# A change to a kernel

A Trainium2 kernel in raw Bass for eight cores. Each change is traced through the code before it is run; then its result is given, and at the end why.

## The inputs

From the reference program:

~~~python
D_MODEL = 1024
BATCH = 1
SEQ = 1024
DEPTH = 1
CHUNK = 64
LEFT_CHUNKS = 8
BAND = (LEFT_CHUNKS + 1) * CHUNK
REL_CLIP = 128
REL_TABLE = CHUNK + REL_CLIP
RWKV_HEAD_DIM = 64
RWKV_WIDTH = D_MODEL
RWKV_HEADS = RWKV_WIDTH // RWKV_HEAD_DIM
DECAY_LORA = 64
ICLR_LORA = 64
GATE_LORA = 160
RWKV_IN = 3 * RWKV_WIDTH + DECAY_LORA + ICLR_LORA + GATE_LORA
ATT_HEAD_DIM = 64
ATT_WIDTH = D_MODEL
ATT_HEADS = ATT_WIDTH // ATT_HEAD_DIM
IN_WIDTH = RWKV_IN + 3 * ATT_WIDTH + 2 * D_MODEL
MEM_TOKENS = 256
MEM_HEADS = 4
MEM_WIDTH = D_MODEL // 2
MEM_HEAD_DIM = MEM_WIDTH // MEM_HEADS
FFN_HIDDEN = ((8 * D_MODEL) // 3 + 255) // 256 * 256
NORM_EPS = 1e-6
GROUP_NORM_EPS = 64e-5
MASK_VALUE = -1e30
kernel_name = "hybrid_rwkv7_chunkattn_gated_block"
_drawn_inputs = setup_inputs
def setup_inputs(seed: int = 0) -> dict:
    key = jax.random.key(seed)
    ks = iter(jax.random.split(key, 48))
    def nrm(shape, scale):
        return jax.random.normal(next(ks), shape, jnp.float32) * scale
    def gain(width=D_MODEL):
        return 1.0 + nrm((DEPTH, width), 0.02)
    L = DEPTH
    return {
        "x": nrm((BATCH, SEQ, D_MODEL), 1.0),
        "mem": nrm((BATCH, MEM_TOKENS, D_MODEL), 1.0),
        "g_pre_mix": gain(),
        "g_post_mix": gain(),
        "w_in": nrm((L, D_MODEL, IN_WIDTH), D_MODEL ** -0.5),
        "shift_mix": jax.random.uniform(next(ks), (L, RWKV_IN), jnp.float32),
        "decay_base": jax.random.uniform(next(ks), (L, RWKV_WIDTH), jnp.float32, -6.0, -1.0),
        "decay_up": nrm((L, DECAY_LORA, RWKV_WIDTH), DECAY_LORA ** -0.5),
        "iclr_base": nrm((L, RWKV_WIDTH), 0.5),
        "iclr_up": nrm((L, ICLR_LORA, RWKV_WIDTH), ICLR_LORA ** -0.5),
        "gate_up": nrm((L, GATE_LORA, RWKV_WIDTH), GATE_LORA ** -0.5),
        "key_norm_scale": 0.85 + nrm((L, RWKV_WIDTH), 0.02),
        "key_iclr_scale": 1.0 + nrm((L, RWKV_WIDTH), 0.02),
        "bonus_scale": nrm((L, RWKV_HEADS, RWKV_HEAD_DIM), 0.1),
        "lnx_w": gain(RWKV_WIDTH),
        "lnx_b": nrm((L, RWKV_WIDTH), 0.02),
        "rel_bias": nrm((L, ATT_HEADS, REL_TABLE), 0.1),
        "w_branch_a": nrm((L, RWKV_WIDTH, D_MODEL), RWKV_WIDTH ** -0.5),
        "w_branch_b": nrm((L, ATT_WIDTH, D_MODEL), ATT_WIDTH ** -0.5),
        "w_out": nrm((L, D_MODEL, D_MODEL), D_MODEL ** -0.5),
        "g_pre_cross": gain(),
        "g_post_cross": gain(),
        "g_mem": gain(),
        "w_q_mem": nrm((L, D_MODEL, MEM_WIDTH), D_MODEL ** -0.5),
        "w_kv_mem": nrm((L, D_MODEL, 2 * MEM_WIDTH), D_MODEL ** -0.5),
        "w_o_mem": nrm((L, MEM_WIDTH, D_MODEL), MEM_WIDTH ** -0.5),
        "g_pre_ffn": gain(),
        "g_post_ffn": gain(),
        "w_ffn_in": nrm((L, D_MODEL, 2 * FFN_HIDDEN), D_MODEL ** -0.5),
        "w_ffn_out": nrm((L, FFN_HIDDEN, D_MODEL), FFN_HIDDEN ** -0.5),
    }
def setup_inputs(seed=0):
    import zlib
    import numpy as np
    out = dict(_drawn_inputs(seed))
    spreads = {}
    factors = {'g_post_mix': 3.771,
     'key_norm_scale': 3.572,
     'key_iclr_scale': 3.351,
     'lnx_w': 3.913,
     'lnx_b': 3.724,
     'rel_bias': 5.006,
     'g_pre_cross': 4.537,
     'g_post_cross': 12.656,
     'g_mem': 2.949,
     'g_pre_ffn': 3.923,
     'g_post_ffn': 26.455}
    for name, (base, spread) in spreads.items():
        noise = np.random.default_rng([zlib.crc32(name.encode()), seed]).standard_normal(out[name].shape)
        drawn = base * np.exp(spread * noise) if base else spread * noise
        out[name] = __import__('jax').numpy.asarray(drawn.astype(out[name].dtype))
    for name, factor in factors.items():
        out[name] = (out[name] * factor).astype(out[name].dtype)
    return out
~~~

## The kernel

This version passes the check below. Parts that the changes do not touch are left out, as marked.

~~~python
from contextlib import ExitStack
import numpy as np
import concourse.bass as bass
from concourse import mybir
F32 = mybir.dt.float32
F32R = mybir.dt.float32r
ALU = mybir.AluOpType
ACT = mybir.ActivationFunctionType
AX = mybir.AxisListType
P = 128
CORES = 8
D = 1024
SEQ = 1024
KT = D // P
NT = SEQ // P
HALF = 512
PAIRS = D // P
C = 64
NC = SEQ // C
OWN = SEQ - P
N = 64
GRP = NT // 2
NB = 2 * NT
# ... lines 24 to 31 left out
MH = 4
# ... lines 33 to 56 left out
PAIR_BLOCKS = ("k", "v", "ak", "av", "r", "aq")
WHOLE_BLOCKS = ("r", "aq")
LORA_BLOCKS = 3
BLOCK_ORDER = [(name, i) for i in range(PAIRS) for name in PAIR_BLOCKS]
BLOCK_ORDER[1:1] = [("l0", 0)]
BLOCK_ORDER += [(f"{name}{h}", PAIRS) for name in ("mk", "mv") for h in range(MH)]
BLOCK_ORDER += [("l1", PAIRS), ("l2", PAIRS)]
BLOCKS = len(BLOCK_ORDER)
SPLIT_BLOCKS = [(name, i) for name, i in BLOCK_ORDER if name not in WHOLE_BLOCKS]
SPLIT_NAMES = {name for name, _ in SPLIT_BLOCKS}
RAWS, SPLITS = 2, 2
SQRT_SET, SIGMOID_SET, EXP_SET, SILU_SET = "sqrt_and_others", "sigmoid_and_others", "natural_log_exp_and_others", "silu_and_others"
# ... lines 69 to 77 stand in the diff
PE_NEXT.update({12: ["r"], 13: ["aq"]})
PE_NEXT.update({14 + n: [f"av{n}"] for n in range(4)})
PE_UP, PE_UP_FIRST = {5: ["up0"], 6: ["up1"], 8: ["kk"]}, {4: ["l0"], 6: ["up0"], 7: ["up1"], 8: ["kk"]}
PE_MEMORY = {8: ["mT0", "mT1"], 10: ["mk0", "mk1"], 11: ["mk2", "mk3"], 12: ["mv0", "mv1"], 13: ["mv2", "mv3"], 15: ["mV0"], 16: ["mV1"], 17: ["l1", "l2"]}
PE_GATES = {n: [f"ga{2 * n}", f"ga{2 * n + 1}"] for n in range(4)}
PE_GATES.update({4 + n: [f"gb{2 * n}", f"gb{2 * n + 1}"] for n in range(4)})
PE_LAST = {n: [f"wb{n}"] for n in range(3)}
PE_LAST.update({3 + n: [f"wb{2 * n + 3}", f"wb{2 * n + 4}"] for n in range(4)})
PE_LAST.update({7 + n: [f"wb{11 + n}"] for n in range(5)})
# ... lines 87 to 94 stand in the diff
PLACES.update({name: ["0", ONE] for name in ("av", "l0")})
PLACES["sc"] = [U_, "0", ONE]
LATE_SPLITS = [SPLIT_BLOCKS.index((name, PAIRS)) for name in ("mk0", "mk1")]
INVERSE_OPS = 2 * B32 + 1
ITERATIONS = PAIRS + 2
def product_of(name):
    product = name.rstrip("0123456789")
    if product in PARTS:
# ... lines 103 to 109 stand in the diff
    if i < PAIRS:
        found = found + (PE_UP if i else PE_UP_FIRST).get(slot, [])
    if i == PAIRS:
        found = found + PE_MEMORY.get(slot, [])
    state = PE_STATE.get(slot, []) if after else []
# ... lines 115 to 121 stand in the diff
        for slot in range(SLOTS):
            for name in steps_at(i, slot):
                product, _, last = product_of(name)
                if last:
                    for place in PLACES[product]:
                        at[place] = at.get(place, 0) + 1
                        counts[place, product, i] = at[place]
    return counts
class Env:
    def __init__(self, nc, ctx):
        self.nc, self.ctx = nc, ctx
    def sb(self, name, shape, dt=F32, ctx=None):
        return (ctx or self.ctx).enter_context(self.nc.sbuf_tensor(name, shape, dt))
    def sem(self, *names):
        found = [self.ctx.enter_context(self.nc.semaphore(n)) for n in names]
        return found if len(found) > 1 else found[0]
def hybrid_block(nc, a, out):
    with ExitStack() as ctx:
# ... lines 140 to 152 left out
        e.psum = ctx.enter_context(nc.psum_tensor("banks", [P, 8 * HALF], F32))
        e.ps = [e.psum[:, b * HALF:(b + 1) * HALF] for b in range(8)]
        e.bias_d = nc.dram_tensor("bias_scratch", (2 * PAIRS, P, BAND), F32, kind="Internal").ap()
        e.const_in, e.ext_out, e.bias_out = e.sem("const_in", "ext_out", "bias_out")
        with ExitStack() as mix:
# ... lines 158 to 162 left out
            e.w_in = [e.sem(f"w_in{s}") for s in range(RAWS)]
            e.w_high, e.w_low = e.sem("w_high", "w_low")
# ... lines 165 to 170 left out
def norm_phase(e):
    nc, d = e.nc, e.d
    with ExitStack() as ctx:
        xb = e.sb("x_tok", [P, NT, D], ctx=ctx)
        junk = e.sb("squares", [P, D], ctx=ctx)
        st = e.sb("stats", [P, 2, NT], ctx=ctx)
        ext = e.sb("ext", [2 * PAIRS, EXT], ctx=ctx)
        x_in = [e.sem(f"x_in{i}") for i in range(NT)]
        par_in, rel_in, squared, ms_made, sd_made, rs_made, x_normed, transposed, hi_made, lo_made, ext_made = e.sem(
            "par_in", "rel_in", "squared", "ms_made", "sd_made", "rs_made", "x_normed", "transposed", "hi_made", "lo_made", "ext_made")
        bank = lambda kt: e.ps[kt % 8]
# ... lines 182 to 217 left out
        def _(vec):
            def scales(g):
# ... lines 220 to 224 left out
                for i in range(4 * g, 4 * g + 4):
                    nc.vector.tensor_scalar(xb[:, i], xb[:, i], st[:, 0, i:i + 1], None, ALU.mult).then_inc(x_normed, 1)
            scales(0)
            vec.wait_ge(rel_in, 16)
            nc.vector.tensor_copy(ext[:, 0:511], ext[:, 511:512].broadcast_to([2 * PAIRS, 511])).then_inc(ext_made, 1)
# ... lines 230 to 268 left out
    done = sum(n for at, n in LEVELS_AT.items() if at < slot)
    return range(done, done + LEVELS_AT.get(slot, 0))
def mix_phase(e, mix):
    nc, d = e.nc, e.d
    sb = lambda name, shape, dt=F32: e.sb(name, shape, dt, mix)
    counts = count_products()
# ... lines 275 to 284 left out
    lam = sb("chunk_decay", [P, 3, NC])
    Km, Qm, Vm = (sb(n, [P, NT, P]) for n in ("kt_tok", "kq_tok", "v_tok"))
    A32, AT = (sb(n, [P, NB, B32]) for n in ("a_blocks", "a_below"))
    X32 = A32
    T, Bs, FA = (sb(n, [P, NB, C]) for n in ("inverse", "b_lower", "f_rows"))
    A_lane = sb("a_lanes", [P, B32, B32])
    T_lane = sb("inverse_lanes", [P, B32, B32 // 2])
    W_lane = sb("lane_products", [P, max((B32 - 1 - s) * (s // 2 + 1) for s in range(B32))])
# ... lines 293 to 299 stand in the diff
    Bm = pr[:].rearrange("p j c -> p (j c)")[:, 0:SEQ].rearrange("p (t m) -> p t m", m=P)
    wide = lambda t: (t if isinstance(t, bass.AP) else t[:]).rearrange("p n k -> p (n k)")
    pT = [wide(T)[:, 0:BAND], wide(FA)[:, 0:BAND]]
    vtm = sb("att_v_tok", [P, BANDT, P])
    qT = sb("att_q", [P, P])
    top, less_top, sums, parts = (sb(n, [P, 2]) for n in ("att_max", "att_less_max", "att_sums", "att_parts"))
# ... lines 306 to 309 left out
    many = lambda ap, n: ap.rearrange("p (a t) -> p a t", a=1).broadcast_to([P, n, ap.shape[1]])
    each = lambda ap, n: ap.rearrange("p (c t) -> p c t", t=1).broadcast_to([P, ap.shape[1], n])
    by_chunk = lambda ap: ap.rearrange("p (c t) -> p c t", t=C)
# ... lines 313 to 317 left out
    rows = [slice(0, N), slice(N, P)]
# ... lines 319 to 321 left out
    chunk = lambda t, c: t[:, c * C:(c + 1) * C]
    BANKS_OF = {"0": [6], ONE: [7], X_: [4, 5], T_: [0, 1], U_: [2, 3]}
    banks_of = lambda name: [e.ps[b] for place in PLACES[name] for b in BANKS_OF[place]]
    one_of = lambda name: banks_of(name)[0]
    def two_of(name):
        b = BANKS_OF[PLACES[name][0]][0]
        return e.psum[:, b * HALF:(b + 2) * HALF]
    w_in, w_hi, w_lo = e.w_in, e.w_high, e.w_low
    lup_in, bias_in, mask_in = e.sem("lup_in", "bias_in", "mask_in")
    filled, emptied = ({place: e.sem(f"place{place}_{n}") for place in BANKS_OF} for n in ("filled", "emptied"))
    mem_in, m_sq, m_ms, m_root, m_rs, m_xn, m_hi = e.sem("mem_in", "m_sq", "m_ms", "m_root", "m_rs", "m_xn", "m_high")
    g_in, b_in = ([e.sem(f"{name}_unit{n}_in") for n in range(count)] for name, count in (("gate", GATE_RING), ("b", B_UNITS)))
    g_used = e.sem("gate_units_used")
# ... lines 335 to 347 stand in the diff
    def taken_out(eng, name, i):
        for place in PLACES[name]:
            eng.wait_ge(emptied[place], counts[place, name, i])
    def product_done(eng, name, i):
        place = PLACES[name][-1]
        eng.wait_ge(filled[place], counts[place, name, i])
# ... lines 354 to 378 left out
    def _(sp):
# ... lines 380 to 398 left out
        for b in range(RAWS, BLOCKS):
# ... lines 400 to 404 left out
            before, of = BLOCK_ORDER[b - RAWS]
            if before in WHOLE_BLOCKS:
                product_done(sp, before, of)
            else:
                sp.wait_ge(w_lo, split_of(before, of) + 1)
# ... lines 410 to 417 left out
    def _(pool):
        tt = nc.gpsimd.tensor_tensor
# ... lines 420 to 428 left out
        def next_pair(name, i):
# ... lines 430 to 433 left out
            elif name == "b":
# ... lines 435 to 440 left out
                tt(bt[:], kk, a[:], ALU.mult).then_inc(products, 1)
            elif name == "bt":
                pool.wait_ge(products, made("b", i))
                pool.wait_ge(exps, 4 * i + 4)
                tt(bt[:], bt[:], L[:], ALU.mult).then_inc(products, 1)
            elif name == "kq":
                if i:
                    filled_with(pool, "TQ", i)
                tt(kq[:], kk, dec, ALU.mult).then_inc(products, 1)
            elif name == "kp":
                pool.wait_ge(am_made, i + 1)
                tt(kz[:], kz[:], a[:], ALU.mult).then_inc(products, 1)
            elif name == "kt":
# ... lines 454 to 456 left out
                tt(kt_[:], kz[:], L[:], ALU.mult).then_inc(products, 1)
            elif name == "rt":
                taken_out(pool, "r", i)
                tt(rt[:, i % 2], rz, lam_own[:], ALU.mult).then_inc(products, 1)
        tt(e.h_own[:], e.hi[:, :, OWN - 1:].bitcast(F32), e.lo[:, :, OWN - 1:].bitcast(F32), ALU.add).then_inc(own_made, 1)
# ... lines 462 to 476 left out
    def _(pe):
        mm, tr = nc.tensor.matmul, nc.tensor.transpose
        def project(name, i, kts, spans):
            n = split_of(name, i)
            s = n % SPLITS
            places, banks = PLACES[name], banks_of(name)
            if kts[0] == 0:
                pe.wait_ge(w_lo, n + 1)
            for kt in kts:
                for b, cols in enumerate(spans):
# ... lines 487 to 489 left out
                    last = mm(to, wlo[:, s, kt], e.hi[:, kt, cols], start=False, stop=kt == KT - 1)
                    if kt == KT - 1 and (len(places) > 1 or b == len(spans) - 1):
                        last.then_inc(filled[places[b] if len(places) > 1 else places[0]], 1)
        of_rows = [(c, j, h) for first in (0, 1) for c in range(NT) for j, h in ((0, first), (1, 1 - first))]
        of_quarters = [(c, j, h) for c in range(NT) for j in range(2) for h in range(2)]
        all_but_last = lambda order: [(c, j, h) for c, j, h in order if (c, h) != (NT - 1, 1)]
        crossed = ((0, 0), (1, 1), (0, 1), (1, 0))
        def step(name, i):
            product, first, _ = product_of(name)
            if first:
                for place in PLACES[product]:
                    if counts[place, product, i] > 1:
# ... lines 502 to 507 stand in the diff
                u = part + (PARTS["ga"] if product == "gb" else 0)
                pe.wait_ge(own_made, 1)
                pe.wait_ge(g_in[u % GATE_RING], 16 * (u // GATE_RING + 1))
                for n in range(2):
                    kt = part // 2 * 2 + n
                    last = mm(banks[part % 2], e.h_own[:, kt, 1:], gate_unit(u)[:, n], start=kt == 0, stop=kt == KT - 1)
                last.then_inc(done if part == PARTS[product] - 1 else g_used, 1)
            elif product == "wb":
# ... lines 516 to 518 left out
                last = mm(banks[n % 2], e.yb[:, kt], halves(b_homes[n])[:, part % 2], start=kt == 0, stop=kt == KT - 1)
# ... lines 520 to 526 left out
            elif name in ("r", "aq"):
                pe.wait_ge(own_made, 1)
# ... lines 529 to 564 left out
            elif name == "bon":
                pe.wait_ge(products, made("rk", i - 1))
                mm(banks[0][:, 0:2], rk, ones[:, 0:P:N], start=True, stop=True).then_inc(done, 1)
# ... lines 568 to 572 left out
            elif name == "sc":
# ... lines 574 to 577 left out
                mm(banks[2], qT[down, :], kT[down, 0:HALF], start=True, stop=True).then_inc(filled["0"], 1)
                mm(banks[1][:, 0:P], qT[up, :], kT[up, HALF:BAND], start=True, stop=True).then_inc(filled[U_], 1)
                mm(banks[3][:, 0:P], qT[down, :], kT[down, HALF:BAND], start=True, stop=True).then_inc(filled[ONE], 1)
            elif name in ("pT0", "pT1"):
                pe.wait_ge(probs_normed, 2 * (i - 1) + part + 1)
# ... lines 583 to 585 left out
            elif name == "out":
# ... lines 587 to 589 left out
                for t in range(BANDT):
                    for j in range(2):
                        last = mm(banks[0][rows[j], 0:P], vtm[:, t, rows[j]], tile(pT[j], t), start=t == 0, stop=t == BANDT - 1, skip_group_check=True)
                last.then_inc(done, 1)
            elif name in ("TV", "TB", "TQ", "TK"):
                src = {"TB": bt, "TK": kt_, "TQ": kq, "TV": vz}[name]
                if name == "TV":
                    taken_out(pe, "v", i - 1)
                else:
                    pe.wait_ge(products, made("rt", i - 1))
# ... lines 600 to 612 stand in the diff
                pe.wait_ge(v_kept, i - 1)
                v_pair = tile(e.v_own, i - 2)
                for j, h in crossed:
                    last = mm(banks[j][rows[h], 0:N], Kr[rows[h], j, :], v_pair[rows[h], rows[j]], start=True, stop=False, skip_group_check=True)
                last.then_inc(yv_mm, 1)
# ... lines 618 to 624 stand in the diff
            elif name == "A":
                pe.wait_ge(products, made("kq", i - 1))
                for c in range(NC):
                    for j in range(2):
                        last = one((chunk(banks[j], c // 2)[rows[c % 2]], chunk(bt, c)[rows[j]], chunk(kq, c)[rows[j]]))
                last.then_inc(done, 1)
            elif name == "B":
                pe.wait_ge(products, made("kt", i - 1))
                for c in range(NC):
                    for j in range(2):
                        last = one((chunk(banks[j], c // 2)[rows[c % 2]], chunk(kq, c)[rows[j]], chunk(kt_, c)[rows[j]]))
# ... lines 636 to 675 left out
            elif name == "ownK":
                taken_out(pe, "ownF", i)
                taken_out(pe, "B", i)
                for j, h in crossed:
                    last = one((banks[j][rows[h], 0:C], Bs[rows[h], j * NT + NT - 1], FO[rows[h], j]))
                last.then_inc(done, 1)
            elif name == "ownQ":
                taken_out(pe, "ownF", i)
                taken_out(pe, "TQ", i)
                for j in range(2):
                    for h in range(2):
                        last = one((banks[h][rows[j], 0:C], Qm[rows[h], NT - 1, rows[j]], FO[rows[h], j]))
                last.then_inc(done, 1)
            elif name == "QE":
# ... lines 690 to 702 stand in the diff
        for i in range(ITERATIONS):
            for slot in range(SLOTS):
                for name in steps_at(i, slot):
                    step(name, i)
    @block.scalar
    def _(act):
# ... lines 709 to 726 left out
        def last_pair(name, i):
            part = int(name[-1]) if name[-1].isdigit() else 0
            if name in ("exp0", "exp1"):
                act.wait_ge(top_made, i)
                go(pr[:, part], pr[:, part], ACT.Exp, bias=less_top[:, part:part + 1], accum_out=sums[:, part:part + 1]).then_inc(probs_made, 1)
            elif name in ("scale0", "scale1"):
                act.wait_ge(sums_made, i)
                go(pr[:, part], pr[:, part], ACT.Copy, scale=parts[:, part:part + 1]).then_inc(probs_normed, 1)
            elif name == "avT":
                filled_with(act, name, i)
                go(vtm[:].rearrange("p t m -> p (t m)"), two_of(name)[:, 0:BAND], ACT.Copy).then_inc(emptied[U_], 1)
            elif name in ("pT0", "pT1"):
                filled_with(act, name, i)
                go(pT[part], two_of(name)[:, 0:BAND], ACT.Copy).then_inc(emptied[X_], 1)
            elif name == "out":
                filled_with(act, name, i)
                go(e.yb[:, i - 1, :], one_of(name)[:, 0:P], ACT.Copy).then_inc(emptied[ONE], 1)
            elif name == "bon":
                filled_with(act, name, i)
                go(e.bonus[:, 2 * (i - 1):2 * i], one_of(name)[:, 0:2], ACT.Copy).then_inc(emptied[ONE], 1)
        def scan(name, i):
            place = PLACES[name][0]
            filled_with(act, name, i)
            if name == "A":
                for q in range(BLK):
                    part = slice(q * B32, (q + 1) * B32)
                    at_ = q % PER * B32
                    go(A32[part], by_chunk(two_of(name)[part])[:, :, at_:at_ + B32], ACT.Copy).then_inc(a_copied, 1)
            elif name in ("TV", "TB", "TQ", "TK"):
                dst = {"TB": Bm, "TK": Km, "TQ": Qm, "TV": Vm}[name]
                if name == "TV":
                    go(tile(e.v_own, i - 1), tile(two_of(name), NT - 1), ACT.Copy).then_inc(v_kept, 1)
                go(wide(dst), two_of(name), ACT.Copy).then_inc(emptied[place], 1)
            elif name == "D32":
                for odd in odd_rows:
                    done = go(T[odd, :, 0:B32], by_chunk(two_of(name)[odd])[:, :, 0:B32], ACT.Copy)
                done.then_inc(emptied[place], 1)
            elif name == "F":
                go(wide(FA), two_of(name), ACT.Copy).then_inc(emptied[place], 1)
            elif name == "ownF":
                go(FO[:], by_bank(two_of(name))[:, :, 0:C], ACT.Copy).then_inc(emptied[place], 1)
# ... lines 768 to 847 left out
        def memory(name, i):
# ... lines 849 to 866 left out
            elif name == "scaled":
                act.wait_ge(m_rs, 1)
                for t in range(2):
                    go(mem_tok[t][:], mem_tok[t][:], ACT.Copy, scale=mem_st[:, 4 + t:5 + t]).then_inc(m_xn, 1)
# ... lines 871 to 876 left out
            elif name in ("ga", "gb"):
# ... lines 878 to 881 left out
                go(e.sg[:, ("ga", "gb").index(name)], two_of(name), ACT.Sigmoid).then_inc(emptied[PLACES[name][0]], 1)
            elif name in ("l1", "l2"):
                filled_with(act, name, i)
                go(e.sgate[:, part - 1], one_of(name)[:, P:2 * P], ACT.Copy, scale=om[:, Q_LORA + part:Q_LORA + part + 1]).then_inc(scaled, 1)
                taken_out(act, name, i)
                go(e.sgate[:, part - 1], e.sgate[:, part - 1], ACT.Sigmoid).then_inc(sg_made, 1)
            else:
# ... lines 889 to 891 left out
                go(dst[:, part * n:(part + 1) * n], one_of(name)[:, 0:n], ACT.Copy).then_inc(emptied[PLACES[name][0]], 1)
# ... lines 893 to 913 left out
    def _(vec):
        tt, ts, stt = nc.vector.tensor_tensor, nc.vector.tensor_scalar, nc.vector.scalar_tensor_tensor
        def shift(dst, mix_, name, i):
            src = two_of(name)
            vec.wait_ge(scaled, scaled_to(name, i))
            upper = stt(out=dst[:, HALF:], in0=src[:, HALF - 1:SEQ - 1], scalar=mix_, in1=dst[:, HALF:], op0=ALU.mult, op1=ALU.add)
            if name == "l0":
                upper.then_inc(emptied[ONE], 1)
            stt(out=dst[:, 1:HALF], in0=src[:, 0:HALF - 1], scalar=mix_, in1=dst[:, 1:HALF], op0=ALU.mult, op1=ALU.add).then_inc(emptied[PLACES[name][0]], 1)
        def shift_own(dst, mix_, name, i):
            vec.wait_ge(scaled, scaled_to(name, i))
# ... lines 925 to 934 stand in the diff
                filled_with(vec, name, i)
                for j, place in ((0, U_), (1, "0")):
                    b = BANKS_OF[place][0]
                    nc.vector.tensor_tensor_reduce(out=pr[:, j], in0=e.psum[:, b * HALF:b * HALF + BAND], in1=bias[:, j], scale=1.0, scalar=-3e38, op0=ALU.add, op1=ALU.max,
                                                   accum_out=top[:, j:j + 1]).then_inc(emptied[place], 1)
                vec.wait_ge(emptied[U_], counts[U_, name, i])
                vec.wait_ge(emptied["0"], counts["0", name, i])
                ts(less_top[:], top[:], -1.0, None, ALU.mult).then_inc(emptied[ONE], 1)
                vec.wait_ge(emptied[ONE], counts[ONE, name, i])
                vec.sem_inc(top_made, 1)
            elif name == "sums":
                vec.wait_ge(probs_made, 2 * i)
                nc.vector.reciprocal(parts[:], sums[:]).then_inc(sums_made, 1)
        def next_pair(name, i):
# ... lines 949 to 956 left out
            elif name in ("scan0", "scan1"):
                n = int(name[4])
                taken_out(vec, f"up{n}", i)
                nc.vector.tensor_tensor_scan(L[:, hs[n]], e.consts[:, C_RST:C_RST + HALF], L[:, hs[n]], 0.0, ALU.mult, ALU.add).then_inc(scanned, 1)
            elif name == "kk":
# ... lines 962 to 964 left out
                done.then_inc(emptied[X_], 1)
            elif name == "kk normed":
                vec.wait_ge(root_made, i + 1)
                stt(out=kk, in0=kz[:], scalar=param(i, KNS), in1=kk, op0=ALU.mult, op1=ALU.mult).then_inc(products, 1)
        def memory(name, i):
            part = int(name[-1]) if name[-1].isdigit() else 0
            if name == "mean":
                vec.wait_ge(m_sq, 2)
                ts(mem_st[:, 0:2], mem_st[:, 0:2], 1.0 / D, EPS, ALU.mult, ALU.add).then_inc(m_ms, 1)
# ... lines 974 to 976 left out
            elif name in ("mT0", "mT1"):
# ... lines 978 to 982 left out
                done.then_inc(emptied[PLACES[name][0]], 1)
            elif name in ("l1", "l2"):
                shift_own(e.sgate[:, part - 1], e.par[:, Q_LORA + part:Q_LORA + part + 1], name, i)
        def levels(i, slot):
# ... lines 987 to 989 left out
            for s in cleared_at(slot):
# ... lines 991 to 994 left out
                tt(W, each(A_lane[:, s, s + 1:], pairs), row, ALU.mult).then_inc(inv, 1)
                vec.wait_ge(inv, n + 2 + 2 * s)
                tt(T_lane[:, s + 1:, 0:pairs], T_lane[:, s + 1:, 0:pairs], W, ALU.subtract).then_inc(inv, 1)
        def scan(name, i):
            n = INVERSE_OPS * (i - 1)
            if name == "rk":
                vec.wait_ge(products, made("rt", i - 1))
                stt(out=rk, in0=rz, scalar=param(i - 1, BON), in1=kz[:, OWN:], op0=ALU.mult, op1=ALU.mult).then_inc(products, 1)
            elif name == "A":
                vec.wait_ge(a_copied, BLK * i)
                nc.vector.tensor_copy(AT[:], by_chunk(two_of(name))[:, :, B32:C]).then_inc(emptied[T_], 1)
                by_lane = A32[:].rearrange("p n (j x) -> p j x n", x=1).broadcast_to([P, B32, 2, NB])
                nc.vector.transpose(A_lane[:].rearrange("p j i -> p i j"), by_lane).then_inc(inv, 1)
            elif name == "B":
                filled_with(vec, name, i)
                tt(Bs[:], by_chunk(two_of(name)), many(const(C_LOW, C), NB), ALU.mult).then_inc(emptied[T_], 1)
            elif name == "own":
# ... lines 1012 to 1014 left out
                tt(own[:], src, upto, ALU.mult).then_inc(emptied[X_], 1)
# ... lines 1016 to 1026 left out
            elif name == "X32":
                filled_with(vec, name, i)
                ts(X32[:], by_chunk(two_of(name))[:, :, 0:B32], -1.0, None, ALU.mult).then_inc(emptied[T_], 1)
            elif name == "KE":
                filled_with(vec, name, i)
                taken_out(vec, "TK", i)
                tt(by_head(Km), by_head(Km), two_of(name).rearrange("p (j c k) -> p j c k", j=2, k=N), ALU.subtract).then_inc(emptied[X_], 1)
            elif name == "ownK":
                filled_with(vec, name, i)
                tt(Kr[:], own[:, :, 1], by_bank(two_of(name))[:, :, 0:C], ALU.subtract).then_inc(emptied[U_], 1)
            elif name == "ownQ":
                filled_with(vec, name, i)
                tt(Gr[:], by_bank(rt[:, (i - 1) % 2]), by_bank(two_of(name))[:, :, 0:C], ALU.subtract).then_inc(emptied[T_], 1)
            elif name == "QE":
                filled_with(vec, name, i)
# ... lines 1042 to 1055 stand in the diff
                    if of_scan:
                        scan("transposed", i)
                    for name in of_next:
                        next_pair(name, i)
                    for name in of_scan:
                        scan(name, i)
# ... lines 1062 to 1071 stand in the diff
                for name in of_next:
                    next_pair(name, i)
                if i == PAIRS:
                    for name in VEC_MEMORY.get(slot, ()):
# ... lines 1076 to 1083 stand in the diff
LAST = {name: FIRST[name] + k for name, k in UNITS}
N_UNITS = sum(k for _, k in UNITS)
FFN_UNITS = (FIRST["f0g"], FIRST["fd"])
RING, SPLIT_RING = 9, 4
WHOLE = ("co",)
SPLIT_UNITS = [u for name, k in UNITS if name not in WHOLE for u in range(FIRST[name], FIRST[name] + k)]
WHOLE_UNITS = [u for name, k in UNITS if name in WHOLE for u in range(FIRST[name], FIRST[name] + k)]
def splits_after():
    after = {}
    for k, u in enumerate(SPLIT_UNITS):
# ... lines 1094 to 1102 left out
def tail_phase(e):
    nc, d = e.nc, e.d
    with ExitStack() as ctx:
        sb = lambda name, shape, dt=F32: e.sb(f"tail_{name}", shape, dt, ctx)
# ... lines 1107 to 1119 left out
        st, gst, sm = sb("stats", [P, 16]), sb("group_stats", [P, 4, 2 * PAIRS]), sb("cross_small", [P, 4, MH])
        u_in = [e.sem(f"u_in{s}") for s in range(RING)]
        w_hi, w_lo, bonus_made, y_gated, scaled_b = e.sem("u_high", "u_low", "bonus_made", "y_gated", "scaled_b")
        yT_lo, mT_lo, hT_lo, hidT_lo = e.sem("yT_low", "mT_low", "hT_low", "hidT_low")
        u_done, rows_in, rows_in2, rows_in3, gup_in, x_in, out_done = e.sem("u_done", "rows_in", "rows2_in", "rows3_in", "gup_in", "x_own_in", "out_done")
        n_sq, n_ms, n_root, n_rs, n_scaled, x_made, xn_made = e.sem("n_sq", "n_ms", "n_root", "n_rs", "n_scaled", "residual_made", "xn_made")
        gn, gn_root, gate_mm = e.sem("gn", "gn_root", "gate_mm")
        yT_mm, yT_copied, merged, mT_mm, mT_copied, hT_mm, hT_copied = e.sem("yT_mm", "yT_copied", "merges", "mT_mm", "mT_copied", "hT_mm", "hT_copied")
        q_copied, qT_mm, qT_copied, s_mm, s_max, s_exp, s_norm, pT_mm, pT_copied, o_mm, o_copied = e.sem(
            "q_copied", "qT_mm", "qT_copied", "s_mm", "s_max", "s_exp", "s_norm", "pT_mm", "pT_copied", "o_mm", "o_copied")
        silu, hid_made, hidT_mm, hidT_copied = e.sem("silu_made", "hid_made", "hidT_mm", "hidT_copied")
# ... lines 1131 to 1133 left out
        each = lambda ap, n: ap.rearrange("p (c t) -> p c t", t=1).broadcast_to([P, ap.shape[1], n])
# ... lines 1135 to 1159 left out
        def _(pe):
            mm, tr = nc.tensor.matmul, nc.tensor.transpose
# ... lines 1162 to 1190 left out
            place = lambda n: lambda kt: (ahi[:, n, kt], alo[:, n, kt])
# ... lines 1192 to 1250 left out
        def _(act):
# ... lines 1252 to 1323 left out
            def hidden_T(n):
                of = new_tiles(n)
# ... lines 1326 to 1341 left out
        def _(vec):
            tt, ts, stt = nc.vector.tensor_tensor, nc.vector.tensor_scalar, nc.vector.scalar_tensor_tensor
# ... lines 1344 to 1439 left out
            def hidden_T(n):
                of = new_tiles(n)
# ... lines 1442 to 1457 left out
        def _(pool):
            tt = nc.gpsimd.tensor_tensor
# ... lines 1460 to 1482 left out
    row, pair = np.arange(B32)[:, None], np.arange(B32 // 2)[None, :]
# ... lines 1484 to 1486 left out
    row, col = np.arange(P)[:, None], np.arange(BAND)[None, :]
    seen = (col >= row // CH * CH) & (col < LEFT + (row // CH + 1) * CH) & (core * P + P - BAND + col >= 0)
    return np.where(seen, 0.0, MASKED).astype(np.float32)
def lay_out(i):
# ... lines 1491 to 1495 left out
    aq, ak, av = (blocks_of(cols(base + n * D, D)) for n in range(3))
# ... lines 1497 to 1509 left out
    rows = np.stack([sm[0:D], sm[D:2 * D], sm[2 * D:3 * D], a["decay_base"], a["iclr_base"], a["key_norm_scale"], a["key_iclr_scale"], a["bonus_scale"].reshape(-1)])
# ... lines 1511 to 1525 left out
def kernel(**inputs):
# ... lines 1527 to 1531 left out
    maps = [{**shared, "x_win": np.ascontiguousarray(x_windows[n]), "att_mask": attention_mask(n)} for n in range(CORES)]
# ... lines 1533 to 1538 left out
~~~

## The check

Each version is built for the chip and then run in the instruction-level simulator with its race detector on. The run must end, and the outputs must be finite and agree with the reference within bounds. A version can fail by a data race, a semaphore race, a deadlock, NaN or inf, wrong values, a read of memory that it has not written, or a refusal by the build. The simulator fills memory that was never written with NaN and refuses most reads of bytes that still belong to an earlier tile.

## Change 1, to the kernel above

~~~diff
--- before.py
+++ after.py
@@ -69,9 +69,8 @@
 SLOTS = 18
 PE_SCAN = {0: ["A"], 2: ["B"], 4: ["TV"], 7: ["own"], 9: ["TB"], 10: ["TQ"], 11: ["TK"], 12: ["X32"], 13: ["D32"], 14: ["F", "ownF"], 15: ["KE", "ownK", "ownQ"], 16: ["QE", "H"]}
 PE_ATT = {1: ["sc"], 3: ["avT"], 5: ["pT0"], 6: ["pT1"], 7: ["out"], 8: ["bon"]}
-PE_STATE = {2: ["seq1"], 12: ["yv", "Y"]}
-PE_STATE.update({3 + n: [f"seq{2 * n + 2}", f"seq{2 * n + 3}"] for n in range(4)})
-PE_STATE.update({7 + n: [f"seq{10 + n}"] for n in range(5)})
+PE_STATE = {2: ["h0", "h1", "g1"], 4: ["h2", "g2"], 6: ["h3", "g3"], 8: ["h4"], 10: ["h5"], 12: ["yv", "Y"]}
+TREE = ("h1", "g1", "h2", "g2", "h3", "g3", "h4", "h5")
 PE_NEXT = {n: [f"k{2 * n}", f"k{2 * n + 1}"] for n in range(4)}
 PE_NEXT.update({4 + n: [f"v{2 * n}", f"v{2 * n + 1}"] for n in range(4)})
 PE_NEXT.update({8 + n: [f"ak{n}"] for n in range(4)})
@@ -87,8 +86,8 @@
 PARTS = {"k": 8, "v": 8, "ak": 4, "av": 4, "ga": 8, "gb": 8, "wb": 16}
 GATE_UNITS, GATE_RING, B_UNITS = 16, 4, 8
 ONE, X_, T_, U_ = "1", "X", "T", "U"
-PLACES = {f"seq{n}": ["0"] for n in range(1, 15)}
-PLACES.update({name: [ONE] for name in ("out", "bon", "r", "aq", "l1", "l2", "mk1", "mk3", "mv1", "mv3", "mV0", "mV1")})
+PLACES = {f"h{n}": ["0"] for n in range(1, 6)}
+PLACES.update({name: [ONE] for name in ("g1", "g2", "g3", "out", "bon", "r", "aq", "l1", "l2", "mk1", "mk3", "mv1", "mv3", "mV0", "mV1")})
 PLACES.update({name: [X_] for name in ("k", "pT0", "pT1", "own", "kk", "TB", "TK", "D32", "ownF", "KE", "H", "mT0", "ga", "wb")})
 PLACES.update({name: [T_] for name in ("A", "B", "v", "TQ", "X32", "F", "ownQ", "mT1", "gb")})
 PLACES.update({name: [U_] for name in ("avT", "TV", "up0", "up1", "ak", "Y", "ownK", "QE", "mk0", "mk2", "mv0", "mv2")})
@@ -103,7 +102,9 @@
         return product, name == f"{product}0", name == f"{product}{PARTS[product] - 1}"
     if name == "yv":
         return "Y", True, False
-    return name, name != "Y", True
+    if name == "h0":
+        return "h1", True, False
+    return name, name not in ("Y", "h1"), True
 def steps_at(i, slot):
     scan, after = 1 <= i <= PAIRS, i >= 2
     found = PE_SCAN.get(slot, []) + PE_ATT.get(slot, []) if scan else []
@@ -115,7 +116,7 @@
     filler = (PE_NEXT if i < PAIRS else PE_GATES if i == PAIRS else PE_LAST).get(slot, [])
     if slot > 11:
         return filler + state + found
-    return state[:1] + found + filler[:1] + state[1:] + filler[1:]
+    return state[:1] + found + state[1:] + filler
 def count_products():
     at, counts = {}, {}
     for i in range(ITERATIONS):
@@ -293,7 +294,7 @@
     T32, TT32 = (sb(n, [P, HALF]) for n in ("inverse_blocks", "inverse_blocks_T"))
     own = sb("own_rows", [P, 2, 2, C])
     FO, Kr, Gr = (sb(n, [P, 2, C]) for n in ("own_f_rows", "own_v_rows", "own_state_rows"))
-    GT, H = (sb(n, [P, 2, NT, N]) for n in ("chunk_map", "chunk_add"))
+    GT, H = sb("chunk_map", [P, 2, NT, N]), sb("chunk_add", [P, NT, N])
     st = sb("state", [P, 2, N])
     kT, vT, mask = (sb(n, [P, BAND]) for n in ("att_k", "att_v", "att_mask"))
     pr, bias = (sb(n, [P, 2, BAND]) for n in ("probs", "bias"))
@@ -335,13 +336,14 @@
     om_made, scaled, tanh_made, sg_made = e.sem("om_made", "scaled", "tanh_made", "sg_made")
     scanned, exps, sq_made, ln_made, root_made, am_made, products, dec_set = e.sem("scanned", "exps", "sq_made", "ln_made", "root_made", "am_made", "products", "dec_set")
     a_copied, start_in, inv, t_set, yv_mm = e.sem("a_copied", "inv_start_in", "inverse", "t_set", "yv_mm")
-    bias_masked, top_made, probs_made, sums_made, probs_normed, v_kept, own_made = e.sem(
-        "bias_masked", "top_made", "exp_made", "parts_made", "probs_scaled", "v_kept", "own_made")
+    bias_masked, top_made, probs_made, sums_made, probs_normed, v_kept, own_made, first_maps, odd_mm = e.sem(
+        "bias_masked", "top_made", "exp_made", "parts_made", "probs_scaled", "v_kept", "own_made", "first_maps", "odd_mm")
     made = lambda name, n: len(PRODUCTS) * n + PRODUCTS.index(name) + 1
     block_of = lambda name, i: BLOCK_ORDER.index((name, i))
     split_of = lambda name, i: SPLIT_BLOCKS.index((name, i))
     SCALED = [(name, i) for name, i in BLOCK_ORDER if name in ("l0", "l1", "l2", "k", "v", "r")]
     scaled_to = lambda name, i: SCALED.index((name, i)) + 1
+    SECOND_MAPS, FIRST_MAPS = (1, 3, 5, 6), (2, 4)
     def filled_with(eng, name, i):
         for place in PLACES[name]:
             eng.wait_ge(filled[place], counts[place, name, i])
@@ -502,6 +504,7 @@
                         pe.wait_ge(emptied[place], counts[place, product, i] - 1)
             part = int(name[len(name.rstrip("0123456789")):] or 0)
             one = lambda n: mm(*n, start=True, stop=True, skip_group_check=True)
+            onto = lambda n: mm(*n, start=False, stop=True, skip_group_check=True)
             banks = banks_of(product)
             done = filled[PLACES[product][0]]
             if product in ("ga", "gb"):
@@ -600,13 +603,55 @@
                 for t in range(NT):
                     last = tr(tile(two_of(name), t), tile(src, t), e.ident)
                 last.then_inc(done, 1)
-            elif name[:3] == "seq":
-                c = int(name[3:])
+            elif name == "h0":
+                for c in range(NT - 1):
+                    for j in range(2):
+                        last = mm(chunk(banks[0], c)[rows[j]], Km[rows[1], c, rows[j]], Vm[rows[1], c, rows[j]], start=c == 0, stop=False, skip_group_check=True)
+                last.then_inc(odd_mm, 1)
+            elif name == "h1":
+                taken_out(pe, "H", i - 1)
                 taken_out(pe, "QE", i - 1)
-                taken_out(pe, "H", i - 1)
+                pe.wait_ge(odd_mm, i - 1)
+                for c in range(NT - 1):
+                    for j in range(2):
+                        last = onto((chunk(banks[0], c)[rows[j]], GT[rows[j], 1, c, :], H[rows[j], c, :]))
+                last.then_inc(done, 1)
+            elif name == "g1":
+                pe.wait_ge(first_maps, i - 1)
+                for place, c in enumerate(SECOND_MAPS + FIRST_MAPS):
+                    for j in range(2):
+                        maps = (GT[rows[j], 0, c, :], GT[rows[j], 1, c, :])
+                        last = one((chunk(banks[0], place)[rows[j]], *(maps if c in SECOND_MAPS else maps[::-1])))
+                last.then_inc(done, 1)
+            elif name == "h2":
+                taken_out(pe, "g1", i)
+                for c in (1, 3, 5):
+                    for j in range(2):
+                        last = onto((chunk(banks[0], c)[rows[j]], GT[rows[j], 1, c, :], H[rows[j], c - 1, :]))
+                last.then_inc(done, 1)
+            elif name == "g2":
                 for j in range(2):
-                    state = H[rows[j], 0, 0, :] if c == 1 else st[rows[j], c % 2, :]
-                    last = one((banks[0][rows[j], 0:N], GT[rows[j], c % 2, c // 2, :], state))
+                    one((chunk(banks[0], 0)[rows[j]], GT[rows[j], 1, 2, :], GT[rows[j], 1, 3, :]))
+                    last = one((chunk(banks[0], 1)[rows[j]], GT[rows[j], 1, 5, :], GT[rows[j], 1, 4, :]))
+                last.then_inc(done, 1)
+            elif name == "h3":
+                taken_out(pe, "g2", i)
+                for j in range(2):
+                    onto((chunk(banks[0], 3)[rows[j]], GT[rows[j], 1, 3, :], H[rows[j], 1, :]))
+                    last = onto((chunk(banks[0], 6)[rows[j]], GT[rows[j], 1, 7, :], H[rows[j], 5, :]))
+                last.then_inc(done, 1)
+            elif name == "g3":
+                for j in range(2):
+                    last = one((chunk(banks[0], 0)[rows[j]], GT[rows[j], 1, 5, :], GT[rows[j], 1, 7, :]))
+                last.then_inc(done, 1)
+            elif name == "h4":
+                taken_out(pe, "g3", i)
+                for j in range(2):
+                    last = onto((chunk(banks[0], 6)[rows[j]], GT[rows[j], 1, 1, :], H[rows[j], 3, :]))
+                last.then_inc(done, 1)
+            elif name == "h5":
+                for j in range(2):
+                    last = onto((chunk(banks[0], 7)[rows[j]], GT[rows[j], 0, 7, :], st[rows[j], 0, :]))
                 last.then_inc(done, 1)
             elif name == "yv":
                 taken_out(pe, "ownK", i - 1)
@@ -618,7 +663,7 @@
             elif name == "Y":
                 pe.wait_ge(yv_mm, i - 1)
                 taken_out(pe, "ownQ", i - 1)
-                taken_out(pe, f"seq{NC - 2}", i)
+                taken_out(pe, "h5", i)
                 for j, h in crossed:
                     last = mm(banks[j][rows[h], 0:N], Gr[rows[j], h, :], st[rows[j], h, :], start=False, stop=True, skip_group_check=True)
                 last.then_inc(done, 1)
@@ -690,13 +735,15 @@
                 taken_out(pe, "F", i)
                 taken_out(pe, "TQ", i)
                 for c, j, h in all_but_last(of_quarters):
-                    last = one((chunk(banks[h], c)[rows[j]], Qm[rows[h], c, rows[j]], FA[rows[h], j * NT + c]))
+                    maps = (Qm[rows[h], c, rows[j]], FA[rows[h], j * NT + c])
+                    last = one((chunk(banks[h], c)[rows[j]], *(maps[::-1] if h == 0 and c < NT - 1 else maps)))
                 last.then_inc(done, 1)
             elif name == "H":
                 taken_out(pe, "KE", i)
                 taken_out(pe, "TV", i)
-                for c, j, h in all_but_last(of_quarters):
-                    last = one((chunk(banks[h], c)[rows[j]], Km[rows[h], c, rows[j]], Vm[rows[h], c, rows[j]]))
+                for c in range(NT):
+                    for j in range(2):
+                        last = one((chunk(banks[0], c)[rows[j]], Km[rows[0], c, rows[j]], Vm[rows[0], c, rows[j]]))
                 last.then_inc(done, 1)
             else:
                 raise KeyError(name)
@@ -925,10 +972,28 @@
             first = 0 if name == "r" else P - 1
             stt(out=dst, in0=one_of(name)[:, first:first + P], scalar=mix_, in1=dst, op0=ALU.mult, op1=ALU.add).then_inc(emptied[ONE], 1)
         def state(name, i):
-            c = int(name[3:])
             filled_with(vec, name, i)
-            stt(out=st[:, (c + 1) % 2, :], in0=one_of(name)[:, 0:N], scalar=lam[:, (i - 2) % 3, c:c + 1], in1=H[:, c % 2, c // 2, :],
-                op0=ALU.mult, op1=ALU.add).then_inc(emptied["0"], 1)
+            place = by_chunk(one_of(name))
+            of = lambda first, step, n: each(lam[:, (i - 2) % 3, first:first + step * (n - 1) + 1:step], N)
+            by = lambda c: lam[:, (i - 2) % 3, c:c + 1]
+            if name == "h1":
+                tt(H[:, 0:6:2, :], place[:, 0:6:2], of(1, 4, 3), ALU.mult).then_inc(emptied["0"], 1)
+            elif name == "g1":
+                nc.vector.tensor_copy(GT[:, 1, 1:8:2, :], place[:, 0:4])
+                tt(GT[:, 1, 2:6:2, :], place[:, 4:6], of(5, 4, 2), ALU.mult).then_inc(emptied[ONE], 1)
+            elif name == "g2":
+                nc.vector.tensor_copy(GT[:, 1, 3, :], place[:, 0])
+                ts(GT[:, 1, 5, :], place[:, 1], by(11), None, ALU.mult).then_inc(emptied[ONE], 1)
+            elif name == "h2":
+                tt(H[:, 1:6:4, :], place[:, 1:6:4], of(3, 8, 2), ALU.mult).then_inc(emptied["0"], 1)
+            elif name == "g3":
+                nc.vector.tensor_copy(GT[:, 1, 1, :], place[:, 0]).then_inc(emptied[ONE], 1)
+            elif name == "h3":
+                ts(H[:, 3, :], place[:, 3], by(7), None, ALU.mult).then_inc(emptied["0"], 1)
+            elif name == "h4":
+                ts(st[:, 0, :], place[:, 6], by(13), None, ALU.mult).then_inc(emptied["0"], 1)
+            elif name == "h5":
+                stt(out=st[:, 1, :], in0=place[:, 7], scalar=by(14), in1=H[:, 7, :], op0=ALU.mult, op1=ALU.add).then_inc(emptied["0"], 1)
         def last_pair(name, i):
             if name == "sc":
                 vec.wait_ge(bias_masked, i)
@@ -1042,14 +1107,15 @@
                 tt(GT[:].rearrange("p h c k -> p (h c) k"), many(const(C_EYE, N), NB), by_chunk(two_of(name)), ALU.subtract).then_inc(emptied[U_], 1)
             elif name == "H":
                 filled_with(vec, name, i)
-                scale = lam[:, (i - 1) % 3].rearrange("p (c h k) -> p h c k", h=2, k=1).broadcast_to([P, 2, NT, N])
-                tt(H[:], two_of(name).rearrange("p (h c k) -> p h c k", h=2, k=N), scale, ALU.mult).then_inc(emptied[X_], 1)
+                tt(H[:], by_chunk(one_of(name)), each(lam[:, (i - 1) % 3, 0:NC:2], N), ALU.mult).then_inc(emptied[X_], 1)
+                vec.wait_ge(emptied[U_], counts[U_, "QE", i])
+                tt(GT[:, 0, 1:NT - 1, :], GT[:, 0, 1:NT - 1, :], each(lam[:, (i - 1) % 3, 2:NC - 2:2], N), ALU.mult).then_inc(first_maps, 1)
         ts(om[:], e.par[:], -1.0, 1.0, ALU.mult, ALU.add).then_inc(om_made, 1)
         nc.vector.memset(by_chunk(dec)[:, :, 0], 1.0).then_inc(dec_set, 1)
         vec.wait_ge(om_made, 1)
         for i in range(ITERATIONS):
             for slot in range(SLOTS):
-                states = [name for name in steps_at(i, slot) if name[:3] == "seq"]
+                states = [name for name in TREE if name in steps_at(i, slot)]
                 of_scan = VEC_SCAN.get(slot, ()) if 1 <= i <= PAIRS else ()
                 of_next = (VEC_NEXT if i else VEC_FIRST).get(slot, ()) if i < PAIRS else ()
                 if slot == 12:
@@ -1062,10 +1128,12 @@
                     if i < PAIRS:
                         next_pair("kk normed", i)
                     continue
-                for name in states[:1]:
+                for name in states if slot > 2 else ():
                     state(name, i)
                 for name in of_scan:
                     scan(name, i)
+                for name in states if slot == 2 else ():
+                    state(name, i)
                 if 1 <= i <= PAIRS:
                     for name in VEC_ATT.get(slot, ()):
                         last_pair(name, i)
@@ -1076,8 +1144,6 @@
                         memory(name, i)
                 if 1 <= i <= PAIRS:
                     levels(i, slot)
-                for name in states[1:]:
-                    state(name, i)
 UNITS = [("wa", 8), ("wo", 8), ("cq", 4), ("co", 4)]
 UNITS += [(f"f{n}{s}", 4) for n in range(FFN // FN) for s in "gu"] + [("fd", FFT)]
 FIRST = {name: sum(k for _, k in UNITS[:n]) for n, (name, _) in enumerate(UNITS)}
~~~

### Trace

1. The hunks in order.
 - PE_STATE: fourteen `seq` steps become h0..h5 and g1..g3 at slots 2, 4, 6, 8 and 10.
 - PLACES: h1..h5 go to place "0" (bank 6), g1..g3 to ONE (bank 7).
 - product_of: h0 opens product h1.
 - steps_at: fillers move behind the state steps up to slot 11.
 - H shrinks from [P,2,8,64] to [P,8,64].
 - Semaphores `first_maps` and `odd_mm` are new, as are SECOND_MAPS and FIRST_MAPS.
 - PE: `onto` and the tree steps are new. Y waits on h5. QE swaps operands for h=0, c<7. H computes even chunks only.
 - VectorE: new `state`. H also scales GT[:,0,1:7]. Order changes at slot 2 and at each slot's end.

2. Counts. h0 gives ("h1", True, False) and h1 gives (h1, False, True). Place "0" therefore rises once for the pair, and h0 alone checks the previous emptying. h1 is excluded from `first`, like Y. At i=2, h0 waits for sc's emptying of "0". h1 then waits for `odd_mm >= 1`, and the first h0 has raised it to 1. At i=9, the last trip, the wait is 8 and h0 has run 8 times. `first_maps` is raised for i=1..8 and awaited as i-1=1..8. Both agree.

3. Do the written bits in bank 6 survive the tree? h0 sets start only at c=0, once per j. rows[0] clears quadrants 0 and 1, rows[1] clears 2 and 3. The Trainium skill (PSUM page) says start clears the bits of the whole 2 KiB bank on those quadrants. Chunks 1..6 thus overwrite, chunk 7 stays clear, and h1..h4 add. h5 writes chunk 7 with start=False onto clear bits, so it overwrites. Other users of "0" are sc at slot 1, av at 14..17 and l0 only at i=0, so none lies between slots 2 and 10. The sum is kept.

4. Can two row tiles collide in bank 6? h0 reads rows[1] and writes both partition halves, while h1 reads rows[j] and writes rows[j]. Different row tiles would meet in one quadrant, but `pe.wait_ge(odd_mm, i - 1)` stands between them. h2..h5 keep row half j on output half j. The g steps do the same in bank 7. No overlap remains.

5. Do VectorE reads of banks 6 and 7 meet PE writes? Each of h2..h5, g2 and g3 is `first`, so it waits for the preceding emptying. h1 only follows h0, before VectorE is released by filled["0"]. Closed.

6. Orientation. Formerly lhsT=GT, with GT = I - Qm^T FA, applies G. The swapped QE leaves G_2c itself in GT[:,0,c] for c=0..6. Chunk 14 (c=7) keeps the old form. VectorE scales c=1..6 by lam[2:14:2], giving L_2c G_2c, where L is the row decay. GT[:,1,c] is still the transpose of G_2c+1.

7. First level. h0 puts kv_2c+1 in chunk c for c=0..6. h1 adds G_2c+1 H[c], with H[c]=lam_2c kv_2c. VectorE h1 scales chunks 0, 2, 4 by lam 1, 5, 9: the additions A_0, A_2, A_4. g1 for c=1,3,5,6 gives (G_2c+1 L_2c G_2c)^T = B_c^T in places 0..3, copied to GT1[1,3,5,7]. For c=2,4 the reversed operands give B_c, scaled by lam 5 and 9 into GT1[2,4] as M_2, M_4.

8. Middle. h2 adds B_c A_(c-1) for c=1,3,5. VectorE scales chunks 1 and 5 by lam 3 and 11, so H[1] is the state after four chunks and H[5] covers pairs 4 and 5. g2 place 0 is M_2^T B_3^T = (B_3 M_2)^T; place 1 is B_5 M_4, scaled by lam 11. h3 adds B_3 M_2 H[1] to chunk 3, times lam 7: the state after eight chunks. It also adds B_6 H[5] to chunk 6 through GT1[7].

9. Last. g3 is (B_6 M_5 M_4)^T into GT1[1]. h4 adds it applied to H[3], times lam 13, giving st[0], the state before chunk 14. h5 applies G_14, then lam 14 and H[7], into st[1]. The old seq13 and seq14 wrote st[0] and st[1] with the same meaning, and Y reads st by h. Values match algebraically, with only the rounding order changed.

10. Overwrites in GT and H. VectorE g1 replaces GT1[1..5] after filled[ONE] from g1. The skill's TensorE page states matmuls complete in program order, so h1 and g1 have read. g2's writes to GT1[3] and [5] follow h2's reads, and g3's write to GT1[1] does too. H[0,2,4] is written after h1 is filled. H[3] is read by h4, which waits for h3's emptying. Copies without their own increment precede an incrementing op on the strict FIFO VectorE queue.

11. The in-place GT scaling waits for emptied[U_] at QE's count, so the read after write is guarded. It touches GT0 only, while h1 may already read GT1: different bytes. g1 waits for first_maps. If VectorE took H before QE this wait would hang, but the lists in VEC_SCAN are left out; PE issues QE before H.

12. h0 reads Km and Vm one iteration later than before. PE's H had already waited for KE and TV of i-1. The next Vm write follows filled TV at slot 4 and the next Km write follows TK at slot 11, both issued after h0. At i=9 a weight prefetch into Km or Vm would clobber them; the definition of b_homes is left out, so this stays open.

13. New blocking order. VectorE h1 and g1 at slot 2 come after scans, and PE issues B before h1, so B is satisfiable. At slot 4 VectorE waits for g2, which PE issues behind TV; TV needs ScalarE's avT copy. At slot 6 g3 is behind pT1 and up1. pT0 at slot 5 preceded seq8, which VectorE took at the start of slot 6, so `sums` cannot have been later than slot 5. ScalarE's slot lists are left out; no printed line closes a cycle.

14. Operands. tensor_tensor takes at most one PSUM input each time. Shapes are [P,3,64], [P,4,64], [P,2,64] and [P,6,64] on both sides. H's even matmuls fill all 8 chunks of one bank, so `by_chunk(one_of)` is fully written. H shrinks by 2 KiB per partition. Lam keeps its index (i-2)%3, and its last use is at slot 10, earlier than the old seq14 at slot 11.

15. Weighing: the algebra, bits, counts and orders close on printed lines. The riskiest new access is the group in bank 6 held open over slots 2..10, closed by h0's start on both halves and the `odd_mm` wait. What remains rests on unseen lists: a hang from slot order, or reuse of Km and Vm at the end. The forecast is a pass.

Verdict before the run: it passes the check (chance of passing: 80 in 100).

### Result

The version passed the check. It also gave the right result on a Trainium2 chip.

## Why change 1 passed

A near version failed with a data race:

~~~text
PsumBankConflict: PSUM bank conflict (core 0): PE WRITE(banks) and the earlier PE WRITE(banks) both use PSUM bank 6, partitions 0-31, and nothing orders them: the earlier instruction is PE instruction #927 and engine PE is only synchronized with PE instructions through #902. PSUM collision: two Tensor Engine matmuls from different row tiles (stationary operands at SBUF partitions 64 and 0, tiling mode 64x64) write the same PSUM bank quadrant (partitions 0-63 and 0-63) without ordering. The PE array runs different row tiles of one tiling mode concurrently; on trn2 this is NRT error 1004 (PSUM_COLLISION) at 4 or more fp32 columns per matmul and silently wrong sums at 1-2 columns.
[cut]
~~~

From that version to this one (the hunks that bear on the fault; 2 others are left out):

~~~diff
--- before.py
+++ after.py
@@ -70,6 +70,6 @@
 PE_SCAN = {0: ["A"], 2: ["B"], 4: ["TV"], 7: ["own"], 9: ["TB"], 10: ["TQ"], 11: ["TK"], 12: ["X32"], 13: ["D32"], 14: ["F", "ownF"], 15: ["KE", "ownK", "ownQ"], 16: ["QE", "H"]}
 PE_ATT = {1: ["sc"], 3: ["avT"], 5: ["pT0"], 6: ["pT1"], 7: ["out"], 8: ["bon"]}
-PE_STATE = {2: ["h1", "g1"], 4: ["h2"], 6: ["h3"], 8: ["h4"], 10: ["h5"], 12: ["yv", "Y"]}
-TREE = ("h1", "g1", "h2", "h3", "h4", "h5")
+PE_STATE = {2: ["h0", "h1", "g1"], 4: ["h2", "g2"], 6: ["h3", "g3"], 8: ["h4"], 10: ["h5"], 12: ["yv", "Y"]}
+TREE = ("h1", "g1", "h2", "g2", "h3", "g3", "h4", "h5")
 PE_NEXT = {n: [f"k{2 * n}", f"k{2 * n + 1}"] for n in range(4)}
 PE_NEXT.update({4 + n: [f"v{2 * n}", f"v{2 * n + 1}"] for n in range(4)})
@@ -88,5 +88,5 @@
 ONE, X_, T_, U_ = "1", "X", "T", "U"
 PLACES = {f"h{n}": ["0"] for n in range(1, 6)}
-PLACES.update({name: [ONE] for name in ("g1", "out", "bon", "r", "aq", "l1", "l2", "mk1", "mk3", "mv1", "mv3", "mV0", "mV1")})
+PLACES.update({name: [ONE] for name in ("g1", "g2", "g3", "out", "bon", "r", "aq", "l1", "l2", "mk1", "mk3", "mv1", "mv3", "mV0", "mV1")})
 PLACES.update({name: [X_] for name in ("k", "pT0", "pT1", "own", "kk", "TB", "TK", "D32", "ownF", "KE", "H", "mT0", "ga", "wb")})
 PLACES.update({name: [T_] for name in ("A", "B", "v", "TQ", "X32", "F", "ownQ", "mT1", "gb")})
@@ -103,5 +103,7 @@
     if name == "yv":
         return "Y", True, False
-    return name, name != "Y", True
+    if name == "h0":
+        return "h1", True, False
+    return name, name not in ("Y", "h1"), True
 def steps_at(i, slot):
     scan, after = 1 <= i <= PAIRS, i >= 2
@@ -115,5 +117,5 @@
     if slot > 11:
         return filler + state + found
-    return state + found + filler
+    return state[:1] + found + state[1:] + filler
 def count_products():
     at, counts = {}, {}
@@ -335,6 +337,6 @@
     scanned, exps, sq_made, ln_made, root_made, am_made, products, dec_set = e.sem("scanned", "exps", "sq_made", "ln_made", "root_made", "am_made", "products", "dec_set")
     a_copied, start_in, inv, t_set, yv_mm = e.sem("a_copied", "inv_start_in", "inverse", "t_set", "yv_mm")
-    bias_masked, top_made, probs_made, sums_made, probs_normed, v_kept, own_made, first_maps = e.sem(
-        "bias_masked", "top_made", "exp_made", "parts_made", "probs_scaled", "v_kept", "own_made", "first_maps")
+    bias_masked, top_made, probs_made, sums_made, probs_normed, v_kept, own_made, first_maps, odd_mm = e.sem(
+        "bias_masked", "top_made", "exp_made", "parts_made", "probs_scaled", "v_kept", "own_made", "first_maps", "odd_mm")
     made = lambda name, n: len(PRODUCTS) * n + PRODUCTS.index(name) + 1
     block_of = lambda name, i: BLOCK_ORDER.index((name, i))
@@ -602,11 +604,13 @@
                     last = tr(tile(two_of(name), t), tile(src, t), e.ident)
                 last.then_inc(done, 1)
+            elif name == "h0":
+                for c in range(NT - 1):
+                    for j in range(2):
+                        last = mm(chunk(banks[0], c)[rows[j]], Km[rows[1], c, rows[j]], Vm[rows[1], c, rows[j]], start=c == 0, stop=False, skip_group_check=True)
+                last.then_inc(odd_mm, 1)
             elif name == "h1":
                 taken_out(pe, "H", i - 1)
-                for c in range(NT):
-                    for j in range(2):
-                        h = int(c < NT - 1)
-                        mm(chunk(banks[0], c)[rows[j]], Km[rows[h], c, rows[j]], Vm[rows[h], c, rows[j]], start=True, stop=False, skip_group_check=True)
                 taken_out(pe, "QE", i - 1)
+                pe.wait_ge(odd_mm, i - 1)
                 for c in range(NT - 1):
                     for j in range(2):
@@ -622,18 +626,25 @@
             elif name == "h2":
                 taken_out(pe, "g1", i)
-                for j in range(2):
-                    for c in (1, 3, 5):
-                        onto((chunk(banks[0], c)[rows[j]], GT[rows[j], 1, c, :], H[rows[j], c - 1, :]))
+                for c in (1, 3, 5):
+                    for j in range(2):
+                        last = onto((chunk(banks[0], c)[rows[j]], GT[rows[j], 1, c, :], H[rows[j], c - 1, :]))
+                last.then_inc(done, 1)
+            elif name == "g2":
                 for j in range(2):
                     one((chunk(banks[0], 0)[rows[j]], GT[rows[j], 1, 2, :], GT[rows[j], 1, 3, :]))
-                    last = one((chunk(banks[0], 2)[rows[j]], GT[rows[j], 1, 5, :], GT[rows[j], 1, 4, :]))
+                    last = one((chunk(banks[0], 1)[rows[j]], GT[rows[j], 1, 5, :], GT[rows[j], 1, 4, :]))
                 last.then_inc(done, 1)
             elif name == "h3":
+                taken_out(pe, "g2", i)
                 for j in range(2):
                     onto((chunk(banks[0], 3)[rows[j]], GT[rows[j], 1, 3, :], H[rows[j], 1, :]))
-                    onto((chunk(banks[0], 6)[rows[j]], GT[rows[j], 1, 7, :], H[rows[j], 5, :]))
-                    last = one((chunk(banks[0], 4)[rows[j]], GT[rows[j], 1, 5, :], GT[rows[j], 1, 7, :]))
+                    last = onto((chunk(banks[0], 6)[rows[j]], GT[rows[j], 1, 7, :], H[rows[j], 5, :]))
+                last.then_inc(done, 1)
+            elif name == "g3":
+                for j in range(2):
+                    last = one((chunk(banks[0], 0)[rows[j]], GT[rows[j], 1, 5, :], GT[rows[j], 1, 7, :]))
                 last.then_inc(done, 1)
             elif name == "h4":
+                taken_out(pe, "g3", i)
                 for j in range(2):
                     last = onto((chunk(banks[0], 6)[rows[j]], GT[rows[j], 1, 1, :], H[rows[j], 3, :]))
@@ -731,5 +742,5 @@
                 taken_out(pe, "KE", i)
                 taken_out(pe, "TV", i)
-                for c in range(NT - 1):
+                for c in range(NT):
                     for j in range(2):
                         last = one((chunk(banks[0], c)[rows[j]], Km[rows[0], c, rows[j]], Vm[rows[0], c, rows[j]]))
@@ -971,15 +982,17 @@
                 nc.vector.tensor_copy(GT[:, 1, 1:8:2, :], place[:, 0:4])
                 tt(GT[:, 1, 2:6:2, :], place[:, 4:6], of(5, 4, 2), ALU.mult).then_inc(emptied[ONE], 1)
+            elif name == "g2":
+                nc.vector.tensor_copy(GT[:, 1, 3, :], place[:, 0])
+                ts(GT[:, 1, 5, :], place[:, 1], by(11), None, ALU.mult).then_inc(emptied[ONE], 1)
             elif name == "h2":
-                nc.vector.tensor_copy(GT[:, 1, 3, :], place[:, 0])
-                ts(GT[:, 1, 5, :], place[:, 2], by(11), None, ALU.mult)
                 tt(H[:, 1:6:4, :], place[:, 1:6:4], of(3, 8, 2), ALU.mult).then_inc(emptied["0"], 1)
+            elif name == "g3":
+                nc.vector.tensor_copy(GT[:, 1, 1, :], place[:, 0]).then_inc(emptied[ONE], 1)
             elif name == "h3":
-                nc.vector.tensor_copy(GT[:, 1, 1, :], place[:, 4])
                 ts(H[:, 3, :], place[:, 3], by(7), None, ALU.mult).then_inc(emptied["0"], 1)
             elif name == "h4":
                 ts(st[:, 0, :], place[:, 6], by(13), None, ALU.mult).then_inc(emptied["0"], 1)
             elif name == "h5":
-                ts(st[:, 1, :], place[:, 7], by(14), None, ALU.mult).then_inc(emptied["0"], 1)
+                stt(out=st[:, 1, :], in0=place[:, 7], scalar=by(14), in1=H[:, 7, :], op0=ALU.mult, op1=ALU.add).then_inc(emptied["0"], 1)
         def last_pair(name, i):
             if name == "sc":
@@ -1095,5 +1108,5 @@
             elif name == "H":
                 filled_with(vec, name, i)
-                tt(H[:, 0:NT - 1, :], by_chunk(one_of(name))[:, 0:NT - 1], each(lam[:, (i - 1) % 3, 0:NC - 2:2], N), ALU.mult).then_inc(emptied[X_], 1)
+                tt(H[:], by_chunk(one_of(name)), each(lam[:, (i - 1) % 3, 0:NC:2], N), ALU.mult).then_inc(emptied[X_], 1)
                 vec.wait_ge(emptied[U_], counts[U_, "QE", i])
                 tt(GT[:, 0, 1:NT - 1, :], GT[:, 0, 1:NT - 1, :], each(lam[:, (i - 1) % 3, 2:NC - 2:2], N), ALU.mult).then_inc(first_maps, 1)
~~~

The riskiest place is bank 6 early in the tree. The odd `Km`/`Vm` products have their stationary operand in `rows[1]`. The sums laid onto them use `rows[j]`, so for j=0 the row tile moves from partition 64 to 0 while the output stays on partitions 0-63. `pe.wait_ge(odd_mm, i - 1)` orders that switch. The semaphore is raised by the last matmul of h0, and TensorE matmuls complete in program order.

The near version had no such wait. Its first loop switched with `h = int(c < NT - 1)`, from `rows[1]` to `rows[0]` at c=7. The `onto` matmuls with j=1 switched back from `rows[0]` to `rows[1]`, and those with j=0 stood on the other row tile from the odd products, all behind only `taken_out(pe, "QE", i - 1)`, which orders no matmul of this loop. The message gives stationary partitions 64 and 0, bank 6, and PE synchronized only through #902. The pair is likely the last odd product with j=0 and the c=7 one; the message does not name it. In this version c=7 goes to `H[:, 7, :]` through product H.

The deciding rule is in the message and in the PSUM skill page: different row tiles of one tiling mode may not write one bank quadrant unordered.

The near version also gave `start=True` to every `Km`/`Vm` product in h1, and to extra products in bank 6 in h2 and h3. By the PSUM page that clears the bits under open sums. Not run. Here only c=0 of h0 starts, and g2 and g3 use bank 7.

The trace in hindsight. The forecast was right. Step 4 decided it, asking about row tiles in bank 6 and closing on the `odd_mm` wait; step 3 closed the accumulation bits with the single start at c=0.

Step 10 is false in "replaces GT1[1..5]": `GT[:, 1, 1:8:2, :]` writes 1, 3, 5 and 7, so with 2 and 4 six maps are replaced, 7 included. PE completion order covers map 7 too.

Steps 11, 12 and 13 left the VectorE order of QE and H, reuse of `Km` and `Vm` in the last trip, and slot order on left-out lists. The passing run settles these for the checker, and the chip run gave the right result.

To carry over. When matmuls that share a PSUM bank are regrouped, list for each output quadrant the start partition of the stationary operand, and find a wait or an explicit drain at every switch of row tile within one tiling mode. Then check that no later start flag falls in a bank quadrant whose sums are still open.
